# A change to a kernel

A Trainium2 kernel in raw Bass. Each change is traced through the code before it is run; then its result is given, and at the end why.

## The inputs

From the reference program:

~~~python
D_MODEL = 1024
BATCH = 1
SEQ = 512
DEPTH = 2
N_MEM = 256
HEAD_DIM = 64
ROPE_DIM = HEAD_DIM // 4
ROPE_THETA = 500000.0
RMS_EPS = 1e-6
N_TOK_HEADS = 12
N_MEM_HEADS = 4
MIX_WIDTH = (N_TOK_HEADS + N_MEM_HEADS) * HEAD_DIM
MEM_Q = N_MEM_HEADS * HEAD_DIM
D_FF = ((8 * D_MODEL // 3 + 255) // 256) * 256
Q_BLOCK = 128
DSA_KV_RANK = 128
DSA_NOPE = HEAD_DIM - ROPE_DIM
IDX_HEADS = 8
IDX_DIM = 64
DSA_TOPK_MAX = 256
DSA_COLS = [N_TOK_HEADS * HEAD_DIM, DSA_KV_RANK, ROPE_DIM,
            IDX_HEADS * IDX_DIM, IDX_DIM, IDX_HEADS, MEM_Q]
NSA_GROUPS = 2
NSA_HPG = N_TOK_HEADS // NSA_GROUPS
CMP_LEN = 32
CMP_STRIDE = 16
CMP_HIDDEN = 128
SLC_LEN = 64
SLC_TOP_MAX = 16
WIN = 512
NSA_Q_BLOCK = 64
FORCE_SCORE = 1e9
NSA_KV = NSA_GROUPS * HEAD_DIM
NSA_COLS = [N_TOK_HEADS * HEAD_DIM, NSA_KV, NSA_KV, NSA_KV, NSA_KV, NSA_KV, NSA_KV,
            N_TOK_HEADS * 3, MEM_Q]
N_A = (DEPTH + 1) // 2
N_B = DEPTH // 2
N_MIXERS = 2
N_GLA_LAYERS = (DEPTH + 1) // 2
def setup_inputs(seed=0):
    out = dict(first_inputs(seed))
    for name, value in second_inputs(seed + 1).items():
        if name != "x":
            out[name + "_2"] = value
    return out
def setup_inputs(seed=0):
    import zlib
    import numpy as np
    out = dict(_drawn_inputs(seed))
    spreads = {}
    factors = {'mem_norm': 8.0,
     'dsa_ckv_norm': 4.453,
     'nsa_cmp_pos_k': 64.0,
     'gla_b_gate_up_2': 8.0,
     'swa_sinks_2': 8.0,
     'ffn_norm': 3.913,
     'nsa_cmp_pos_v': 5.606,
     'nsa_cmp_k_w1': 4.038,
     'nsa_cmp_k_w2': 3.84}
    for name, (base, spread) in spreads.items():
        noise = np.random.default_rng([zlib.crc32(name.encode()), seed]).standard_normal(out[name].shape)
        drawn = base * np.exp(spread * noise) if base else spread * noise
        out[name] = __import__('jax').numpy.asarray(drawn.astype(out[name].dtype))
    for name, factor in factors.items():
        out[name] = (out[name] * factor).astype(out[name].dtype)
    return out
~~~

## The kernel

This version passes the check below. Parts that the changes do not touch are left out, as marked.

~~~python
from collections import namedtuple
from contextlib import ExitStack
import numpy as np
import concourse.bass as bass
from concourse import mybir
F32 = mybir.dt.float32
F32R = mybir.dt.float32r
BF16 = mybir.dt.bfloat16
I32 = mybir.dt.int32
ALU = mybir.AluOpType
ACT = mybir.ActivationFunctionType
AX = mybir.AxisListType
P = 128
SEQ, D, N_MEM, DEPTH = 512, 1024, 256, 2
KT = D // P
TT = SEQ // P
HD, ROPE = 64, 16
# ... lines 18 to 20 left out
FT = D_FF // P
HALF_FT = D_FF2 // P // 2
N_CMP = (SEQ - 32) // 16 + 1
CMP_PAIRS = 16
GLA_HEADS, GLA_CHUNK = 4, 64
N_CHUNK = SEQ // GLA_CHUNK
# ... lines 27 to 31 left out
RING = 4
RAW = 2
AHEAD = RING - 1
# ... lines 35 to 45 left out
def plan():
    jobs = [("kx", 1)] + [(f"qidx{j}", 1) for j in range(4)] + [("widxT", 0), ("ckv", 1), ("mk0.0", 1), ("ckvsum", 0), ("qmem0.0", 1)]
# ... lines 48 to 62 left out
    for stage, h in GLA_STAGES:
        jobs += {"gate": [(f"gg{h}", 1)], "keys": [(f"gket{h}", 0), (f"gatt{h}", 0)],
                 "turn": [(f"got{h}.{j}", 0) for j in range(2)]}.get(stage, [])
    for l in range(DEPTH):
        if l == 1:
# ... lines 68 to 80 stand in the diff
OWN = {f"{prefix}.{j}": 2 + j % 4 for prefix in ("cat0", "cat1", "scat") for j in range(KT)}
# ... lines 82 to 88 stand in the diff
NARROW = {"gates": 3 * TOK_HEADS, "glr": 16}
_chunks = _small = 0
for _name, _c in JOBS:
    CHUNK[_name], SMALL[_name] = _chunks, _small
    if _name not in OWN:
        JOB[_name] = len(JOB)
# ... lines 95 to 97 left out
INVERSES = [name for name, _ in JOBS if "inv" in name]
INVERSES.remove("meminv")
INVERSES[0:0] = ["inv.attn0", "inv.mem"]
for _late in ["inv.ffn0", "inv.attn1", "inv.ffn1", "inv.mixpre0", "inv.x"]:
    INVERSES.insert(INVERSES.index("inv.mixpost0"), _late)
INVERSES.insert(INVERSES.index("inv.mixpost1"), "inv.mixpre1")
# ... lines 104 to 109 stand in the diff
RESTS_BY_POOL = KT // 2
SCALED_BANK = {0: 6, 2: 7, 3: 6, 5: 4, 6: 5, 7: 7}
STAYING = [5, 6, 7]
# ... lines 113 to 116 left out
FIRST = {
         "mlppre0": "mup00.0", "mixpre1": "sk", "mlppre1": "mup10.0"}
SUMS = ["attn0", "mem", "ffn0", "attn1", "ffn1", "final", "mixpost0", "mlppre0", "mlppost0",
        "mixpre1", "mixpost1", "mlppre1", "mlppost1"]
SUMMED = ["mixpost0", "mlppost0", "mixpost1", "mlppost1"]
# ... lines 122 to 147 left out
SWA_START = [sum(P * len(key_tiles("swa", before)) for before in range(qt)) for qt in range(TT + 1)]
# ... lines 149 to 152 left out
def program(nc, A):
    with ExitStack() as ctx:
        def sb(name, shape, dt=F32, where=ctx):
            return where.enter_context(nc.sbuf_tensor(name, shape, dt))
        def sem(name):
            return ctx.enter_context(nc.semaphore(name))
# ... lines 159 to 166 left out
            k_dsa = [sb(f"k_dsa_{part}", [P, SEQ], F32R, s) for part in ("hi", "lo")]
# ... lines 168 to 197 left out
            k_nsa = [sb(f"k_nsa_{part}", [P, 4, SEQ], F32R, s) for part in ("hi", "lo")]
# ... lines 199 to 228 left out
            gla_hi = sb("gla_hi", [P, KT, SEQ], F32R, s)
# ... lines 230 to 247 left out
            gla_lo = sb("gla_lo", [P, KT, SEQ], F32R, s)
        with ExitStack() as s:
            sq_q = sb("sq_q", [P, KT, SEQ], where=s)
            sk = sb("sk", [P, SEQ], where=s)
            sv = sb("sv", [P, TT, 2, HD + 1], where=s)
            k_swa = [sb(f"k_swa_{part}", [P, 2, SEQ], F32R, s) for part in ("hi", "lo")]
# ... lines 254 to 262 left out
            mact_hi = sb("mact_hi", [P, HALF_FT, SEQ], F32R, s)
            mact_lo = sb("mact_lo", [P, HALF_FT, SEQ], F32R, s)
# ... lines 265 to 267 left out
            h_hi = sb("h_hi", [P, KT, SEQ], F32R, s)
            h_lo = sb("h_lo", [P, KT, SEQ], F32R, s)
# ... lines 270 to 273 left out
        tmp = sb("tmp", [P, 2, SEQ])
        sq = sb("sq", [P, 2, SEQ])
        sqacc = sb("sqacc", [P, SEQ])
# ... lines 277 to 281 left out
        ident = sb("ident", [P, P])
# ... lines 283 to 288 left out
        ones = sb("ones", [P, P])
        eps = sb("eps", [P, 1])
# ... lines 291 to 302 left out
        eps_out = sb("eps_out", [P, TT])
        both_halves = sb("both_halves", [P, NARROW["gates"]])
        root, inv_root = rinv[:, 0:TT], oscale[:, 0:TT]
# ... lines 306 to 309 left out
        bank = [ctx.enter_context(nc.psum_tensor(f"bank{b}", [P, SEQ], F32)) for b in range(8)]
# ... lines 311 to 342 left out
        def x_bank(k):
            return bank[2 + k][:, :]
        def scaled_bank(k):
# ... lines 346 to 351 stand in the diff
            else:
                eng.wait_ge(x_added, len(ADDED_BY_VECTOR) * b + ADDED_BY_VECTOR.index(k) + 1)
# ... lines 354 to 358 left out
        chunks_used = sem("chunks_used")
        small_done = sem("small_done")
        evacuated = [sem(f"evacuated{b}") for b in range(2)]
        consts_made = sem("consts_made")
        sq_done, sq_added = sem("sq_done"), sem("sq_added")
# ... lines 364 to 366 left out
        inverse_ready, root_ready = sem("inverse_ready"), sem("root_ready")
# ... lines 368 to 371 left out
        eps_made, halves_made = sem("eps_made"), sem("halves_made")
        gain_rounded, gain_split = sem("gain_rounded"), [sem("gain_split_even"), sem("gain_split_odd")]
        gained_sq_done, gained_sq_added = sem("gained_sq_done"), sem("gained_sq_added")
        x_normed, m_scaled = sem("x_normed"), sem("m_scaled")
# ... lines 376 to 381 stand in the diff
        dsa_masked = sem("dsa_masked")
        q1_scaled, mem_q_scaled = sem("q1_scaled"), sem("mem_q_scaled")
        cmp_scored, cmp_reduced, cmp_shifted, cmp_weighed = (sem("cmp_" + n) for n in ("scored", "reduced", "shifted", "weighed"))
        cmp_turned, cmp_moved, cmp_valued, cmp_inverted, cmp_out = (sem("cmp_" + n) for n in ("turned", "moved", "valued", "inverted", "out"))
# ... lines 386 to 410 left out
        def col(name, k=0):
            n = GAINS.index(name) * KT + k if name in GAINS else len(GAINS) * KT + EXTRA.index(name)
            return cols[:, n:n + 1]
        def wait_evacuated(eng, name, later=0):
            n = JOB[name]
            eng.wait_ge(evacuated[n % 2], n // 2 + 1 + later)
        def wait_product(eng, name, later=0):
            chunks = dict(JOBS)[name]
            if chunks:
                eng.wait_ge(chunks_used, CHUNK[name] + chunks + later)
            else:
                eng.wait_ge(small_done, SMALL[name] + 1)
        def of(name):
            return bank[OWN[name] if name in OWN else JOB[name] % 2]
# ... lines 425 to 493 left out
        def _(pool):
# ... lines 495 to 541 left out
            def shift_sink(head):
                pool.wait_ge(max_ready, UNIT0["swa"] + TT * (head + 1))
                if head >= 2:
                    pool.wait_ge(sink_ready, head - 1)
                nc.gpsimd.tensor_tensor(of_head(sink_shift, head), of_head(nmax, head), sinks[:, head:head + 1].to_broadcast([P, TT]),
# ... lines 547 to 561 stand in the diff
                for name in names:
                    end = CHUNK[FIRST[name]] + AHEAD
                    rests(start, end)
                    start = end
                    rests_behind(name)
                return start
            def index_scores(qt, between):
# ... lines 569 to 626 left out
        def _(pe):
            def bank_free(n, per=0, i=0):
                if per or n >= 2:
                    pe.wait_ge(evacuated[n % 2], n // 2 + per // 2 * i)
            def chunk_ready(t, per=0, i=0):
                pe.wait_ge(lo_ready, t + 1 + per * i)
            def three(out, w, xs, first, last, swap=False):
                (wh, wl), (xh, xl) = w, xs
                for n, (a, b) in enumerate(((wh, xh), (wh, xl), (wl, xh))):
                    if swap:
                        a, b = b, a
                    r = nc.tensor.matmul(out, a, b, start=first and n == 0, stop=last and n == 2)
                return r
# ... lines 640 to 666 stand in the diff
                    r = rest(k)
# ... lines 668 to 675 stand in the diff
            def add_scaled(post, k):
                pe.wait_ge(m_scaled, KT * SUMMED.index(post) + LAST_ORDER.index(k) + 1)
                nc.tensor.matmul(x_bank(k), ident[:, :], tmp[:, k % 2, :], start=False, stop=True).then_inc(x_summed, 1)
            def after_norm(out, t, xs, norm):
                for k in range(KT):
                    wh, wl = slot(t, k)
# ... lines 682 to 688 left out
            def slot(t, k, width=P):
                return (w_hi[:, t % RING, k * P:k * P + width], w_lo[:, t % RING, k * P:k * P + width])
# ... lines 691 to 770 left out
            def rounded(name, k):
                pe.wait_ge(gain_rounded, KT * GAINED.index(name) + k + 1)
# ... lines 773 to 1028 left out
            def up(prefix, tiles, norm):
                n0, t0 = JOB[f"{prefix}.0"], CHUNK[f"{prefix}.0"]
                def products(u, i=0):
                    bank_free(n0 + u, 4, i)
                    chunk_ready(t0 + u, 4, i)
                    out = bank[(n0 + u) % 2][:, :]
                    for k in range(KT):
# ... lines 1036 to 1042 stand in the diff
                    for u in range(4):
                        products(u, i)
            def up_late(prefix, tiles, norm):
                n0, t0 = JOB[f"{prefix}.0"], CHUNK[f"{prefix}.0"]
# ... lines 1047 to 1059 left out
                products(second, 1, range(KT // 2, KT)).then_inc(chunks_used, 1)
                for u in range(2, 4):
                    products(tile(u), u, range(KT)).then_inc(chunks_used, 1)
# ... lines 1063 to 1072 stand in the diff
                            chunk_ready(t, step * per_tile, i)
                            ks_ = min(KT, tiles - c * KT)
                            for k in range(ks_):
                                f = c * KT + k
                                if j == 0:
# ... lines 1078 to 1083 stand in the diff
            def memory_keys(l, j):
                pe.wait_ge(mem_rest if l else mem_split, KT)
# ... lines 1086 to 1182 left out
                    column_tile("ks", norm="attn1")
# ... lines 1184 to 1353 left out
            for stage, h in GLA_STAGES:
# ... lines 1355 to 1365 left out
                    gla_outputs(h)
                elif stage == "turn":
# ... lines 1368 to 1374 stand in the diff
                        if k == 6:
                            sum_late("mixpre1")
                        r = three(of("sq0")[:, :], slot(t, k), (h_hi[:, k, :], h_lo[:, k, :]), k == 0, k == KT - 1)
                    r.then_inc(chunks_used, 1)
# ... lines 1379 to 1405 left out
                        swa_scores(1, qt)
# ... lines 1407 to 1421 stand in the diff
                    begin_sum(k + 1)
                add_scaled("mlppost1", k)
        @block.scalar
        def _(act):
# ... lines 1426 to 1431 left out
            def split_ahead(t):
                while following[0] <= min(t + AHEAD, N_CHUNKS - 1):
                    split(following[0])
                    following[0] += 1
            def product(name, c=None):
                n = dict(JOBS)[name]
                if n:
                    split_ahead(CHUNK[name] + n - 1)
                wait_product(act, name)
# ... lines 1441 to 1443 left out
            def square(k, name, src, n=SEQ, **how):
                b = 9 * SUMS.index(name)
                if b or k >= 2:
                    act.wait_ge(sq_added, b + k if k >= 2 else b)
                nc.scalar.activation(square_of(name, k, n), src, ACT.Square, **how).then_inc(sq_done, 1)
# ... lines 1449 to 1459 stand in the diff
                rounded(1)
                gain(0)
                rounded(2)
                gain(1)
                rounded(3)
                rounded(4)
                gain(2)
                rounded(5)
                gain(3)
                rounded(6)
                rounded(7)
                for n, k in enumerate(STAYING):
                    act.wait_ge(post_split[0], (KT - RESTS_BY_POOL) * b + k - RESTS_BY_POOL + 1)
                    nc.scalar.activation(x[:, k, :], added_tile(k), ACT.Copy).then_inc(x_moved, 1)
                act.wait_ge(x_moved, len(STAYING) * (b + 1))
# ... lines 1475 to 1594 left out
            def loop(t0, steps, per, body):
                split_ahead(t0 - 1)
                over = t0 + per * steps + AHEAD > N_CHUNKS
                with act.Fori(0, steps - over) as i:
                    body(i, lambda u: split(t0 + u + AHEAD, per, i))
                following[0] = t0 + per * (steps - over) + AHEAD
                if over:
                    last = steps - 1
                    body(last, lambda u: split_ahead(t0 + per * last + u))
# ... lines 1604 to 1615 left out
            def up_relu(l, half):
                t0, n0 = CHUNK[f"mup{l}{half}.0"], JOB[f"mup{l}{half}.0"]
                c0 = 2 * FT + HALF_FT * (2 * l + half)
                def body(i, ahead):
                    for f in range(4):
                        ahead(f)
                        act.wait_ge(chunks_used, t0 + f + 1 + 4 * i)
                        act.wait_ge(act_made, c0 + f - 1 + 4 * i)
                        nc.scalar.activation(sq[:, f % 2, :], bank[(n0 + f) % 2][:, :], ACT.Relu).then_inc(relu_done, 1)
# ... lines 1625 to 1631 stand in the diff
                        for c in range(per_tile):
                            ahead(j * per_tile + c)
                        act.wait_ge(evacuated[(n0 + j) % 2], (n0 + j) // 2 + 1 + step // 2 * i)
                        act.wait_ge(sq_added, 9 * SUMS.index(name) + j + step * i)
                        tile = src[:, bass.ds(step * i + j, 1), :].rearrange("p a n -> p (a n)")
                        if name in ("attn1", "final"):
                            scale = gains_at(name, j + step * i) if name == "attn1" else both_gains[:, bass.ds(j + step * i, 1)]
                            nc.scalar.activation(h_hi[:, bass.ds(step * i + j, 1), :].rearrange("p a n -> p (a n)"), tile, ACT.Identity,
                                                 scale=scale).then_inc(gain_rounded, 1)
                        nc.scalar.activation(sq[:, j % 2, :], tile, ACT.Square).then_inc(sq_done, 1)
                        if name == "final":
# ... lines 1643 to 1649 stand in the diff
            for k in range(1, KT, 2):
                act.dma_start(x[:, k, :], A["xT"][:, k, :]).then_inc(x_in[k], 16)
# ... lines 1652 to 1908 left out
            for l in range(DEPTH):
# ... lines 1910 to 1936 left out
                call(ACT.Sqrt)
                for j in range(KT - 1):
# ... lines 1939 to 1959 stand in the diff
                        act.wait_ge(x_moved, len(STAYING) * len(FOLLOWED) + k + 1)
# ... lines 1961 to 1963 left out
        def _(dve):
# ... lines 1965 to 1971 left out
            def add_square(k, name, n=SEQ, per=0, i=0):
                b = SUMS.index(name)
                dve.wait_ge(sq_done, KT * b + k + 1 + per * i)
                dve.wait_ge(sq_added, 9 * b + k + 1 + per * i)
                acc = sum_tile(name)[:, 0:n]
                nc.vector.tensor_tensor(acc, acc, square_of(name, k, n), ALU.add).then_inc(sq_added, 1)
            def last_square_apart(name):
                dve.wait_ge(sq_added, 9 * SUMS.index(name) + KT)
                dve.sem_inc(sq_added, 1)
            def roots_on_diagonal(job, n=SEQ):
                a = n // P
                wait_evacuated(dve, job)
                nc.vector.reciprocal(inv_root[:, 0:a], root[:, 0:a]).then_inc(inverse_ready, 1)
# ... lines 1985 to 2197 left out
            def up_relu(l, half):
                n0, t0 = JOB[f"mup{l}{half}.0"], CHUNK[f"mup{l}{half}.0"]
                c0, r0 = 2 * FT + HALF_FT * (2 * l + half), HALF_FT * (2 * l + half)
                with dve.Fori(0, HALF_FT // 4) as i:
                    for f in range(4):
# ... lines 2203 to 2209 left out
                        nc.vector.tensor_tensor(mact_lo[:, j, :].rearrange("p a n -> p (a n)"), tmp[:, f % 2, :],
                                                mact_hi[:, j, :].rearrange("p a n -> p (a n)").bitcast(F32), ALU.subtract).then_inc(act_ready, 1)
            def down(prefix, per_tile, step_, name, dst, add):
                n0, t0 = JOB[f"{prefix}.0"], CHUNK[f"{prefix}.0"]
                zero_sum(name)
                if name == "final":
# ... lines 2216 to 2221 stand in the diff
                        ins = nc.vector.tensor_tensor(d, d, b, ALU.add) if add else nc.vector.tensor_copy(d, b)
                        ins.then_inc(evacuated[(n0 + j) % 2], 1)
                        if name in ("attn1", "final"):
# ... lines 2225 to 2227 left out
                            hi, lo = (part[:, bass.ds(step_ * i + j, 1), :].rearrange("p a n -> p (a n)") for part in (h_hi, h_lo))
# ... lines 2229 to 2486 left out
            for l in range(DEPTH):
                if l == 1:
# ... lines 2489 to 2523 left out
                    for head in range(-1, SWA_HEADS):
# ... lines 2525 to 2534 left out
                        elif head in (0, 1):
                            rest_of_queries("swa", last - 1, sq_q[:, last - 1, :], [head])
                        elif head in (2, 3):
# ... lines 2538 to 2578 stand in the diff
                                                       ALU.mult, ALU.subtract).then_inc(post_split[0], 1)
                def add_normed_last(name):
                    rstd = inverse(f"sum.{name}")
                    b = SUMMED.index(name)
                    for k in LAST_ORDER:
                        if k < BY_PE:
                            to = tmp[:, k % 2, :]
                            if k >= 2:
                                dve.wait_ge(x_summed, k - 1)
                        else:
                            to = gained[:, k - BY_PE, :] if k < KT - 1 else scaled_bank(k)
                        nc.vector.scalar_tensor_tensor(to, m[:, k, :], col(name, k), rstd, ALU.mult, ALU.mult).then_inc(m_scaled, 1)
# ... lines 2591 to 2597 stand in the diff
                        wait_product(dve, f"sum.mlppre{l}")
                        step(nc.vector.tensor_scalar(mean_sq[:, :], of(f"sum.mlppre{l}")[:, 0:TT], EPS, None, ALU.add))
# ... lines 2600 to 2606 stand in the diff
    k, n = w.shape
    pad = -n % P
# ... lines 2609 to 2655 left out
        for half in range(2):
# ... lines 2657 to 2660 left out
    inv = 500000.0 ** (-np.arange(0, ROPE, 2, dtype=np.float64) / ROPE)
# ... lines 2662 to 2664 left out
    half = ROPE // 2
# ... lines 2666 to 2683 left out
        for name, src in (("attn", "attn_norm"), ("ffn", "ffn_norm"), ("mem", "mem_norm"), ("mixpre", "ln_mix_pre_2"),
                          ("mixpost", "ln_mix_post_2"), ("mlppre", "ln_mlp_pre_2"), ("mlppost", "ln_mlp_post_2")):
# ... lines 2686 to 2707 left out
def build(nc, arrays):
    A = {n[3:]: nc.dram_tensor(n, a.shape, mybir.dt.from_np(a.dtype), kind="ExternalInput").ap() for n, a in arrays.items()}
    A["out"] = nc.dram_tensor("out", (KT, P, SEQ), F32, kind="ExternalOutput").ap()
# ... lines 2711 to 2719 left out
~~~

## The check

Each version is built for the chip and then run in the instruction-level simulator with its race detector on. The run must end, and the outputs must be finite and agree with the reference within bounds. A version can fail by a data race, a semaphore race, a deadlock, NaN or inf, wrong values, a read of memory that it has not written, or a refusal by the build. The simulator fills memory that was never written with NaN and refuses most reads of bytes that still belong to an earlier tile.

## Change 1, to the kernel above

~~~diff
--- before.py
+++ after.py
@@ -68,13 +68,13 @@
             jobs += [("sk", 1), ("sv", 1), ("sq0", 1), ("svT", 0)] + [(f"sq{j}", 1) for j in range(1, KT)]
             jobs += [(f"scat.{j}", 0) for j in range(KT)]
         jobs += [(f"mix{l}.{j}", 1) for j in range(KT)]
-        jobs += [(f"sum.mixpost{l}", 0)]
+        jobs += [(f"sum.mixpost{l}", 0), (f"sum.mixpost{l}.b", 0)]
         for half in range(2):
             jobs += [(f"mup{l}{half}.{j}", 1) for j in range(HALF_FT)]
             if half:
                 jobs += [(f"sum.mlppre{l}", 0)]
             jobs += [(f"mdown{l}{half}.{j}", 2) for j in range(KT)]
-        jobs += [(f"sum.mlppost{l}", 0)]
+        jobs += [(f"sum.mlppost{l}", 0)] + ([] if l else [(f"sum.mlppost{l}.b", 0)])
     return [j for job in jobs for j in ([job, (inverse_of(job[0]), 0)] if job[0].startswith("sum.") and
                                         "mlppre" not in job[0] else [job])]
 JOBS = plan()
@@ -82,7 +82,8 @@
 OWN["sq0"] = 2
 OWN["sq1"] = 3
 OWN.update({f"sum.mlppre{l}": 3 for l in range(DEPTH)})
-OWN.update({f"inv.{name}": 2 for name in ("mixpost0", "mlppost0", "mixpost1")})
+for _name in ("mixpost0", "mlppost0", "mixpost1"):
+    OWN.update({f"sum.{_name}": 3, f"sum.{_name}.b": 3, f"inv.{_name}": 2, f"inv.{_name}.b": 3})
 OWN.update({f"got{h}.1": 5 for h in range(4)}, gatt0=5)
 OWN.update({f"q0.{j}": 2 + j for j in range(6)}, dsa_k=2, dsa_v=3)
 JOB, CHUNK, SMALL = {}, {}, {}
@@ -104,6 +105,9 @@
 GAINED = ["attn0", "ffn0", "attn1", "ffn1", "mixpre0", "mlppre0", "mixpre1", "mlppre1"]
 AFTER_ADD = ["mlppre0", "mixpre1", "mlppre1"]
 FOLLOWED = {"mixpost0": "mlppre0", "mlppost0": "mixpre1", "mixpost1": "mlppre1"}
+HALVES = [slice(0, SEQ // 2), slice(SEQ // 2, SEQ)]
+HALF_ORDER = [0, 1, 2, 3, 4, 5, 7, 6]
+SECOND_HALF_BANK = 5
 BY_PE = KT // 2
 ADDED_BY_POOL = [1, 4]
 ADDED_BY_VECTOR = [0, 2, 3, 5, 6, 7]
@@ -346,6 +350,14 @@
             return bank[6 + k % 2][:, :]
         def added_tile(k):
             return bank[SCALED_BANK[k]][:, :] if k in STAYING else x[:, k, :]
+        def wait_half_added(eng, b, k):
+            by_vector = [k_ for k_ in HALF_ORDER if k_ in ADDED_BY_VECTOR]
+            if k in ADDED_BY_POOL:
+                eng.wait_ge(half_added_by_pool, len(ADDED_BY_POOL) * b + ADDED_BY_POOL.index(k) + 1)
+            else:
+                eng.wait_ge(half_added, len(ADDED_BY_VECTOR) * b + by_vector.index(k) + 1)
+        def of_half(kind, post, h):
+            return f"{kind}.{post}" + (".b" if h else "")
         def wait_added(eng, b, k):
             if k in ADDED_BY_POOL:
                 eng.wait_ge(x_added_by_pool, len(ADDED_BY_POOL) * b + ADDED_BY_POOL.index(k) + 1)
@@ -376,6 +388,9 @@
         x_added, x_summed, x_moved = sem("x_added"), sem("x_summed"), sem("x_moved")
         x_added_by_pool = sem("x_added_by_pool")
         post_split = [sem("post_split_vector"), sem("post_split_gpsimd")]
+        half_projected, half_squared, half_moved = sem("half_projected"), sem("half_squared"), sem("half_moved")
+        post_rooted, half_scaled, half_added = sem("post_rooted"), sem("half_scaled"), sem("half_added")
+        half_added_by_pool, half_rounded = sem("half_added_by_pool"), sem("half_rounded")
         ckv_normed, roped = sem("ckv_normed"), sem("roped")
         idx_ready, idx_relu, idx_weighed = sem("idx_ready"), sem("idx_relu"), sem("idx_weighed")
         idx_added, idx_chain, idx_summed = sem("idx_added"), sem("idx_chain"), sem("idx_summed")
@@ -547,15 +562,22 @@
                                         ALU.add).then_inc(sink_shifted, 1)
             def rests_behind(name):
                 b = AFTER_ADD.index(name)
-                def added(k):
-                    pool.wait_ge(m_scaled, KT * b + k + 1)
-                    nc.gpsimd.tensor_tensor(x[:, k, :], x[:, k, :], tmp[:, ADDED_BY_POOL.index(k), :], ALU.add).then_inc(x_added_by_pool, 1)
+                def added(h, k):
+                    if h:
+                        pool.wait_ge(m_scaled, KT * b + k + 1)
+                    else:
+                        pool.wait_ge(half_scaled, KT * b + HALF_ORDER.index(k) + 1)
+                    part = x[:, k, HALVES[h]]
+                    nc.gpsimd.tensor_tensor(part, part, tmp[:, ADDED_BY_POOL.index(k), HALVES[h]], ALU.add).then_inc(
+                        x_added_by_pool if h else half_added_by_pool, 1)
                 def rest_of(k):
                     pool.wait_ge(gain_made, RESTS_BY_POOL * b + k + 1)
                     nc.gpsimd.tensor_tensor(h_lo[:, k, :], gained[:, k, :], h_hi[:, k, :].bitcast(F32), ALU.subtract).then_inc(post_split[1], 1)
-                added(1)
+                added(0, 1)
+                added(0, 4)
+                added(1, 1)
                 rest_of(0)
-                added(4)
+                added(1, 4)
                 for k in range(1, RESTS_BY_POOL):
                     rest_of(k)
             def norms(start, names):
@@ -640,27 +662,33 @@
             def filler(n, out):
                 for _ in range(n):
                     nc.tensor.matmul(out[:, 0:3 * P], ident_b[:, :], masks_b[:, :], start=True, stop=True)
-            def two_after_post(names, norm):
+            def two_after_post(names, norm, between):
                 b, tiles = AFTER_ADD.index(norm), [(CHUNK[name], of(name)[:, :]) for name in names]
                 for name in names:
                     bank_free(JOB[name])
                     chunk_ready(CHUNK[name])
-                filler(16, tiles[0][1])
-                def rounded_part(k):
-                    rounded(norm, k)
+                def rounded_part(h, k):
+                    if h:
+                        rounded(norm, k)
+                    else:
+                        pe.wait_ge(half_rounded, KT * b + HALF_ORDER.index(k) + 1)
                     for t, out in tiles:
-                        wh, wl = slot(t, k)
-                        nc.tensor.matmul(out, wh, h_hi[:, k, :], start=k == 0, stop=False)
-                        nc.tensor.matmul(out, wl, h_hi[:, k, :], start=False, stop=False)
+                        for n, w in enumerate(slot(t, k)):
+                            nc.tensor.matmul(out[:, HALVES[h]], w, h_hi[:, k, HALVES[h]], start=h == 0 and k == 0 and n == 0,
+                                             stop=False, skip_group_check=True)
                 def rest(k):
                     if k < RESTS_BY_POOL:
                         pe.wait_ge(post_split[1], RESTS_BY_POOL * b + k + 1)
                     else:
                         pe.wait_ge(post_split[0], (KT - RESTS_BY_POOL) * b + k - RESTS_BY_POOL + 1)
                     t, out = tiles[0]
-                    return nc.tensor.matmul(out, slot(t, k)[0], h_lo[:, k, :], start=False, stop=k == KT - 1)
+                    return nc.tensor.matmul(out, slot(t, k)[0], h_lo[:, k, :], start=False, stop=k == KT - 1, skip_group_check=True)
+                for n, k in enumerate(HALF_ORDER):
+                    rounded_part(0, k)
+                    if n in between:
+                        between[n]()
                 for k in range(KT):
-                    rounded_part(k)
+                    rounded_part(1, k)
                     if k in (2, 5):
                         rest(k // 3)
                 for k in range(2, KT):
@@ -668,8 +696,52 @@
                 r.then_inc(chunks_used, 1)
                 t, out = tiles[1]
                 for k in range(KT):
-                    r = nc.tensor.matmul(out, slot(t, k)[0], h_lo[:, k, :], start=False, stop=k == KT - 1)
+                    r = nc.tensor.matmul(out, slot(t, k)[0], h_lo[:, k, :], start=False, stop=k == KT - 1, skip_group_check=True)
                 r.then_inc(chunks_used, 1)
+            def tile_in_halves(post, name, hi, lo, tiles, between):
+                t, b = CHUNK[name], SUMMED.index(post)
+                bank_free(JOB[name])
+                if b:
+                    pe.wait_ge(x_moved, len(STAYING) * b)
+                for h, out in enumerate((of(name), bank[SECOND_HALF_BANK])):
+                    for f in range(tiles):
+                        if h == 0 and f % KT == 0:
+                            chunk_ready(t + f // KT)
+                        if h and f in between:
+                            between[f]()
+                        r = three(out[:, HALVES[h]], slot(t + f // KT, f % KT), (hi[:, f, HALVES[h]], lo[:, f, HALVES[h]]),
+                                  f == 0, f == tiles - 1)
+                    if h == 0:
+                        r.then_inc(half_projected, 1)
+                r.then_inc(chunks_used, dict(JOBS)[name])
+            def sums_of_whole_tiles(post):
+                out, first = of(f"sum.{post}"), post.startswith("mlppost")
+                if first:
+                    pe.wait_ge(eps_made, int(post[-1]) + 1)
+                    for a in range(TT):
+                        nc.tensor.matmul(out[:, a:a + 1], ident[:, :], eps_out[:, a:a + 1], start=a == 0, stop=False, skip_group_check=True)
+                pe.wait_ge(sq_added, 9 * SUMS.index(post) + KT)
+                for a in range(TT):
+                    nc.tensor.matmul(out[:, a:a + 1], sqacc[:, a * P:(a + 1) * P], ones[:, 0:1], start=a == 0 and not first,
+                                     stop=False, skip_group_check=True)
+            def sums_of_half(post, h):
+                out = of(f"sum.{post}")
+                if h:
+                    pe.wait_ge(sq_done, KT * SUMS.index(post) + KT)
+                    pe.wait_ge(post_rooted, 2 * SUMMED.index(post) + 1)
+                else:
+                    pe.wait_ge(half_squared, SUMMED.index(post) + 1)
+                for a in (2 * h, 2 * h + 1):
+                    r = nc.tensor.matmul(out[:, a:a + 1], sq[:, 1, a * P:(a + 1) * P], ones[:, 0:1], start=False, stop=True, skip_group_check=True)
+                r.then_inc(small_done, 1)
+            def spread_half(post, h):
+                job = of_half("inv", post, h)
+                pe.wait_ge(inverse_ready, INVERSES.index(job) + 1)
+                for a in (2 * h, 2 * h + 1):
+                    r = nc.tensor.transpose(of(job)[:, a * P:(a + 1) * P], inv_root[:, a:a + 1].to_broadcast([P, P]), ident[:, :])
+                r.then_inc(small_done, 1)
+            def sums_then_spread(post, sums, spread):
+                return {sums: lambda: sums_of_half(post, 1), spread: lambda: spread_half(post, 1)}
             def begin_sum(k):
                 pe.wait_ge(gain_rounded, KT * GAINED.index("mlppre1") + KT)
                 nc.tensor.matmul(x_bank(k), ident[:, :], x[:, k, :], start=True, stop=False)
@@ -1036,7 +1108,7 @@
                         r = three(out, slot(t0 + u, k), (h_hi[:, k, :], h_lo[:, k, :]), k == 0, k == KT - 1)
                     r.then_inc(chunks_used, 1)
                 if norm:
-                    two_after_post([f"{prefix}.0", f"{prefix}.1"], norm)
+                    two_after_post([f"{prefix}.0", f"{prefix}.1"], norm, sums_then_spread(norm.replace("mlppre", "mixpost"), 2, 6))
                     for u in range(2, 4):
                         products(u)
                 with pe.Fori(1 if norm else 0, tiles // 4) as i:
@@ -1063,10 +1135,10 @@
                 with pe.Fori(1, tiles // 4) as i:
                     for u in range(4):
                         products(tile(u, i), u, range(KT)).then_inc(chunks_used, 1)
-            def down(prefix, hi, lo, tiles, per_tile, step, before):
+            def down(prefix, hi, lo, tiles, per_tile, step, before, apart=None):
                 n0, t0 = JOB[f"{prefix}.0"], CHUNK[f"{prefix}.0"]
-                with pe.Fori(0, KT // step) as i:
-                    for j in range(step):
+                def round_of_tiles(i, js):
+                    for j in js:
                         bank_free(n0 + j, step, i)
                         for c in range(per_tile):
                             t = t0 + j * per_tile + c
@@ -1078,6 +1150,21 @@
                                     pe.wait_ge(act_ready, before + f + 1)
                                 r = three(bank[(n0 + j) % 2][:, :], slot(t, k), (hi[:, f, :], lo[:, f, :]), f == 0, f == tiles - 1)
                             r.then_inc(chunks_used, 1)
+                with pe.Fori(0, KT // step - bool(apart)) as i:
+                    round_of_tiles(i, range(step))
+                if apart:
+                    last = KT // step - 1
+                    for j in range(step - 1):
+                        bank_free(n0 + j, step, last)
+                        for f in range(tiles):
+                            t = t0 + j * per_tile + step * per_tile * last + f // KT
+                            if f % KT == 0:
+                                chunk_ready(t)
+                            r = three(bank[(n0 + j) % 2][:, :], slot(t, f % KT), (hi[:, f, :], lo[:, f, :]), f == 0, f == tiles - 1)
+                            if f % KT == KT - 1:
+                                r.then_inc(chunks_used, 1)
+                    tile_in_halves(apart, f"{prefix}.{KT - 1}", hi, lo, tiles,
+                                   {2: lambda: sums_of_whole_tiles(apart), 3: lambda: sums_of_half(apart, 0), 5: lambda: spread_half(apart, 0)})
             pe.sem_inc(transposed, 2)
             pe.sem_inc(pv_done, 2)
             pe.wait_ge(consts_made, 1)
@@ -1368,7 +1455,7 @@
                     gla_turn(h)
             for l in range(DEPTH):
                 if l == 1:
-                    two_after_post(["sk", "sv"], "mixpre1")
+                    two_after_post(["sk", "sv"], "mixpre1", sums_then_spread("mlppost0", 4, 6))
                     t = CHUNK["sq0"]
                     chunk_ready(t)
                     for k in range(KT):
@@ -1407,15 +1494,20 @@
                     for head in range(SWA_HEADS - 1):
                         swa_round(head)
                     swa_concat()
-                for j in range(l, KT):
+                for j in range(l, KT - 1):
                     column_tile(f"mix{l}.{j}", (h_hi, h_lo) if l else (gla_hi, gla_lo), gla=not l and not j)
-                sum_post(f"mixpost{l}")
+                def first_half_sums(post=f"mixpost{l}"):
+                    sums_of_whole_tiles(post)
+                    sums_of_half(post, 0)
+                tile_in_halves(f"mixpost{l}", f"mix{l}.{KT - 1}", *((h_hi, h_lo) if l else (gla_hi, gla_lo)), KT,
+                               {1: first_half_sums, 4: lambda post=f"mixpost{l}": spread_half(post, 0)})
                 for half in range(2):
                     up(f"mup{l}{half}", HALF_FT, None if half else f"mlppre{l}")
                     if half:
                         sum_squares(f"mlppre{l}")
-                    down(f"mdown{l}{half}", mact_hi, mact_lo, HALF_FT, 2, 2, 2 * FT + HALF_FT * (2 * l + half))
-                sum_post(f"mlppost{l}")
+                    down(f"mdown{l}{half}", mact_hi, mact_lo, HALF_FT, 2, 2, 2 * FT + HALF_FT * (2 * l + half),
+                         "mlppost0" if half and not l else None)
+            sum_post("mlppost1")
             begin_sum(0)
             for k in range(BY_PE):
                 if k + 1 < BY_PE:
@@ -1449,11 +1541,23 @@
             def deviation(job, **how):
                 product(job)
                 nc.scalar.activation(root[:, :], of(job)[:, 0:TT], ACT.Sqrt, **how).then_inc(evacuated[JOB[job] % 2], 1)
-            def round_gained(name):
+            def square_half(h, post, src, **how):
+                act.wait_ge(sq_added, 9 * SUMS.index(post) + KT - 1)
+                nc.scalar.activation(sq[:, 1, HALVES[h]], src, ACT.Square, **how).then_inc(sq_done if h else half_squared, 1)
+            def root_half(h, post, **how):
+                job = of_half("sum", post, h)
+                wait_product(act, job)
+                nc.scalar.activation(root[:, 2 * h:2 * h + 2], of(job)[:, 2 * h:2 * h + 2], ACT.Sqrt, **how).then_inc(post_rooted, 1)
+            def round_gained(name, between):
                 b = AFTER_ADD.index(name)
+                for n, k in enumerate(HALF_ORDER):
+                    wait_half_added(act, b, k)
+                    nc.scalar.activation(h_hi[:, k, HALVES[0]], added_tile(k)[:, HALVES[0]], ACT.Identity, scale=col(name, k)).then_inc(half_rounded, 1)
+                    if n in between:
+                        between[n]()
                 def rounded(k):
                     wait_added(act, b, k)
-                    nc.scalar.activation(h_hi[:, k, :], added_tile(k), ACT.Identity, scale=col(name, k)).then_inc(gain_rounded, 1)
+                    nc.scalar.activation(h_hi[:, k, HALVES[1]], added_tile(k)[:, HALVES[1]], ACT.Identity, scale=col(name, k)).then_inc(gain_rounded, 1)
                 def gain(k):
                     nc.scalar.activation(gained[:, k, :], x[:, k, :], ACT.Identity, scale=col(name, k)).then_inc(gain_made, 1)
                 rounded(0)
@@ -1625,7 +1729,7 @@
                         act.wait_ge(act_made, c0 + f + 1 + 4 * i)
                         nc.scalar.activation(mact_hi[:, bass.ds(4 * i + f, 1), :].rearrange("p a n -> p (a n)"), tmp[:, f % 2, :], ACT.Copy).then_inc(act_rounded, 1)
                 loop(t0, HALF_FT // 4, 4, body)
-            def down(prefix, per_tile, step, name, src):
+            def down(prefix, per_tile, step, name, src, apart=False):
                 t0, n0 = CHUNK[f"{prefix}.0"], JOB[f"{prefix}.0"]
                 def body(i, ahead):
                     for j in range(step):
@@ -1643,7 +1747,17 @@
                             act.wait_ge(gained_sq_added, j + 1 + step * i)
                             nc.scalar.activation(tmp[:, j % 2, :], tile, ACT.Square,
                                                  scale=cols[:, bass.ds(GAINS.index("final") * KT + j + step * i, 1)]).then_inc(gained_sq_done, 1)
-                loop(t0, KT // step, step * per_tile, body)
+                if not apart:
+                    loop(t0, KT // step, step * per_tile, body)
+                    return
+                loop(t0, KT // step - 1, step * per_tile, body)
+                for j in range(KT - step, KT):
+                    split_ahead(t0 + (j + 1) * per_tile - 1)
+                    wait_evacuated(act, f"{prefix}.{j}")
+                    if j < KT - 1:
+                        square(j, name, src[:, j, :])
+                    else:
+                        square_half(0, name, src[:, j, HALVES[0]])
             act.sem_inc(probs_ready, 2)
             act.sem_inc(probT_ready[0], 1)
             act.dma_start(cols[:, :], A["cols"]).then_inc(cols_in, 16)
@@ -1939,21 +2053,29 @@
                     split_ahead(CHUNK[f"mix{l}.{j}"])
                     wait_evacuated(act, f"mix{l}.{j}")
                     square(j, f"mixpost{l}", m[:, j, :])
-                name = f"mix{l}.{KT - 1}"
-                product(name)
+                name, post = f"mix{l}.{KT - 1}", f"mixpost{l}"
+                split_ahead(CHUNK[name])
                 biased = {"bias": col("swa_b_out", KT - 1)} if l else {}
-                square(KT - 1, f"mixpost{l}", of(name)[:, :], **biased)
-                deviation(f"sum.mixpost{l}", bias=eps[:, 0:1])
-                round_gained(f"mlppre{l}")
+                act.wait_ge(half_projected, SUMMED.index(post) + 1)
+                square_half(0, post, of(name)[:, HALVES[0]], **biased)
+                root_half(0, post, bias=eps[:, 0:1])
+                def second_square():
+                    wait_product(act, name)
+                    square_half(1, post, bank[SECOND_HALF_BANK][:, HALVES[1]], **biased)
+                round_gained(f"mlppre{l}", {0: second_square, 4: lambda: root_half(1, post, bias=eps[:, 0:1])})
                 for half in range(2):
                     up_relu(l, half)
-                    down(f"mdown{l}{half}", 2, 2, *((f"mlppost{l}", m) if half else (f"mlppre{l}", x)))
-                deviation(f"sum.mlppost{l}")
+                    down(f"mdown{l}{half}", 2, 2, *((f"mlppost{l}", m) if half else (f"mlppre{l}", x)), apart=half and not l)
                 if l == 0:
-                    round_gained("mixpre1")
+                    root_half(0, "mlppost0")
+                    def second_square():
+                        act.wait_ge(half_moved, SUMMED.index("mlppost0") + 1)
+                        square_half(1, "mlppost0", m[:, KT - 1, HALVES[1]])
+                    round_gained("mixpre1", {6: second_square, 7: lambda: root_half(1, "mlppost0")})
                     for k in range(KT):
                         square(k, "mixpre1", x[:, k, :])
                 else:
+                    deviation("sum.mlppost1")
                     for k in range(BY_PE):
                         act.wait_ge(x_summed, k + 1)
                         move_x(k)
@@ -2216,6 +2338,12 @@
                     nc.vector.memset(spare[:, :], 0.0).then_inc(gained_sq_added, 2)
                 def tiles(i, last=False):
                     for j in range(step_):
+                        if last and name in FOLLOWED and j == step_ - 1:
+                            dve.wait_ge(half_projected, SUMMED.index(name) + 1)
+                            part = dst[:, KT - 1, HALVES[0]]
+                            nc.vector.tensor_tensor(part, part, bank[(n0 + j) % 2][:, HALVES[0]], ALU.add).then_inc(evacuated[(n0 + j) % 2], 1)
+                            last_square_apart(name)
+                            continue
                         b = bank[(n0 + j) % 2][:, :]
                         d = dst[:, bass.ds(step_ * i + j, 1), :].rearrange("p a n -> p (a n)")
                         dve.wait_ge(chunks_used, t0 + (j + 1) * per_tile + step_ * per_tile * i)
@@ -2538,41 +2666,70 @@
                             rest_of_queries("swa", last, sq_q[:, last, :], [head - 2])
                     concat("scat", 2)
                 zero_sum(f"mixpost{l}")
-                for j in range(KT):
+                def out_of_bank(j, to, src):
+                    if l == 0:
+                        return nc.vector.tensor_copy(to, src)
+                    return nc.vector.tensor_scalar(to, src, col("swa_b_out", j), None, ALU.add)
+                for j in range(KT - 1):
                     name = f"mix{l}.{j}"
                     wait_product(dve, name)
-                    if j == KT - 1:
-                        dve.wait_ge(sq_done, KT * SUMS.index(f"mixpost{l}") + KT)
-                    if l == 0:
-                        ins = nc.vector.tensor_copy(m[:, j, :], of(name)[:, :])
-                    else:
-                        ins = nc.vector.tensor_scalar(m[:, j, :], of(name)[:, :], col("swa_b_out", j), None, ALU.add)
-                    ins.then_inc(evacuated[JOB[name] % 2], 1)
-                    if j < KT - 1:
-                        add_square(j, f"mixpost{l}")
+                    out_of_bank(j, m[:, j, :], of(name)[:, :]).then_inc(evacuated[JOB[name] % 2], 1)
+                    add_square(j, f"mixpost{l}")
+                name = f"mix{l}.{KT - 1}"
+                dve.wait_ge(half_squared, SUMMED.index(f"mixpost{l}") + 1)
+                out_of_bank(KT - 1, m[:, KT - 1, HALVES[0]], of(name)[:, HALVES[0]]).then_inc(evacuated[JOB[name] % 2], 1)
                 last_square_apart(f"mixpost{l}")
-                def add_normed_before(name):
+                def second_half_out(post=f"mixpost{l}"):
+                    dve.wait_ge(sq_done, KT * SUMS.index(post) + KT)
+                    out_of_bank(KT - 1, m[:, KT - 1, HALVES[1]], bank[SECOND_HALF_BANK][:, HALVES[1]]).then_inc(half_moved, 1)
+                def second_half_in():
+                    wait_product(dve, f"mdown01.{KT - 1}")
+                    part = m[:, KT - 1, HALVES[1]]
+                    nc.vector.tensor_tensor(part, part, bank[SECOND_HALF_BANK][:, HALVES[1]], ALU.add).then_inc(half_moved, 1)
+                def add_normed_before(name, projection, second_half, moved_at, inverted_at):
                     follow, b = FOLLOWED[name], SUMMED.index(name)
-                    roots_on_diagonal(f"sum.{name}")
-                    wait_product(dve, f"inv.{name}")
-                    rstd = of(f"inv.{name}")[:, :]
-                    def scaled(k):
+                    by_vector = [k for k in HALF_ORDER if k in ADDED_BY_VECTOR]
+                    def inverted(h):
+                        dve.wait_ge(post_rooted, 2 * b + h + 1)
+                        nc.vector.reciprocal(inv_root[:, 2 * h:2 * h + 2], root[:, 2 * h:2 * h + 2]).then_inc(inverse_ready, 1)
+                    def scaled(h, k):
+                        of_tokens, done = HALVES[h], (half_added, x_added)[h]
                         if k in ADDED_BY_POOL:
-                            to = tmp[:, ADDED_BY_POOL.index(k), :]
+                            to = tmp[:, ADDED_BY_POOL.index(k), of_tokens]
                         else:
-                            to = bank[SCALED_BANK[k]][:, :]
+                            to = bank[SCALED_BANK[k]][:, of_tokens]
                             if k in (3, 7):
-                                dve.wait_ge(x_added, len(ADDED_BY_VECTOR) * b + {3: 1, 7: 2}[k])
-                        nc.vector.scalar_tensor_tensor(to, m[:, k, :], col(name, k), rstd, ALU.mult, ALU.mult).then_inc(m_scaled, 1)
-                    def added(k):
-                        dve.wait_ge(m_scaled, KT * b + k + 1)
-                        if b and k == STAYING[0]:
+                                dve.wait_ge(done, len(ADDED_BY_VECTOR) * b + {3: 1, 7: 2}[k])
+                            if h == 0 and SCALED_BANK[k] == SECOND_HALF_BANK:
+                                dve.wait_ge(half_moved, b + 1)
+                        nc.vector.scalar_tensor_tensor(to, m[:, k, of_tokens], col(name, k), of(of_half("inv", name, h))[:, of_tokens],
+                                                       ALU.mult, ALU.mult).then_inc(m_scaled if h else half_scaled, 1)
+                    def added(h, k):
+                        of_tokens = HALVES[h]
+                        if h:
+                            dve.wait_ge(m_scaled, KT * b + k + 1)
+                        else:
+                            dve.wait_ge(half_scaled, KT * b + HALF_ORDER.index(k) + 1)
+                        if b and h == 0 and k == STAYING[0]:
                             dve.wait_ge(x_moved, len(STAYING) * b)
-                        nc.vector.tensor_tensor(added_tile(k), x[:, k, :], bank[SCALED_BANK[k]][:, :], ALU.add).then_inc(x_added, 1)
+                        nc.vector.tensor_tensor(added_tile(k)[:, of_tokens], x[:, k, of_tokens], bank[SCALED_BANK[k]][:, of_tokens],
+                                                ALU.add).then_inc(x_added if h else half_added, 1)
+                    inverted(0)
+                    wait_product(dve, of_half("inv", name, 0))
+                    wait_evacuated(dve, projection)
+                    for ks, k in (((0, 1), 0), ((2, 3), 2), ((4,), 3), ((5,), 5), ((7,), 7), ((6,), 6)):
+                        for k_ in ks:
+                            scaled(0, k_)
+                        added(0, k)
+                        if k == moved_at:
+                            second_half()
+                        if k == inverted_at:
+                            inverted(1)
+                    wait_product(dve, of_half("inv", name, 1))
                     for ks, k in (((0, 1), 0), ((2, 3), 2), ((4,), 3), ((5, 6), 5), ((7,), 6), ((), 7)):
                         for k_ in ks:
-                            scaled(k_)
-                        added(k)
+                            scaled(1, k_)
+                        added(1, k)
                     for k in range(RESTS_BY_POOL, KT):
                         dve.wait_ge(gain_rounded, KT * GAINED.index(follow) + k + 1)
                         nc.vector.scalar_tensor_tensor(h_lo[:, k, :], added_tile(k), col(follow, k), h_hi[:, k, :].bitcast(F32),
@@ -2591,7 +2748,7 @@
                     dve.wait_ge(m_scaled, KT * (b + 1))
                     dve.wait_ge(x_moved, len(STAYING) * len(FOLLOWED))
                     nc.vector.tensor_tensor(x[:, KT - 1, :], x[:, KT - 1, :], scaled_bank(KT - 1), ALU.add).then_inc(x_added, 1)
-                add_normed_before(f"mixpost{l}")
+                add_normed_before(f"mixpost{l}", f"mix{l}.{KT - 1}", second_half_out, 3, 5)
                 for half in range(2):
                     up_relu(l, half)
                     if half:
@@ -2600,7 +2757,7 @@
                         nc.vector.scalar_tensor_tensor(eps_out[:, :], mean_sq[:, :], EPS, mean_sq[:, :], ALU.mult, ALU.mult).then_inc(eps_made, 1)
                     down(f"mdown{l}{half}", 2, 2, f"mlppost{l}" if half else f"mlppre{l}", m, half == 1)
                 if l == 0:
-                    add_normed_before("mlppost0")
+                    add_normed_before("mlppost0", f"mdown01.{KT - 1}", second_half_in, 7, 6)
                 else:
                     add_normed_last("mlppost1")
 def by_columns(w):
~~~

### Trace

1. Hunks in order.
 - plan(): `.b` jobs added for sum.mixpost0/1 and sum.mlppost0.
 - OWN: these sums go to bank 3, first inverses to bank 2, `.b` inverses to bank 3.
 - Constants: HALVES, HALF_ORDER = [0,1,2,3,4,5,7,6], SECOND_HALF_BANK = 5.
 - Helpers wait_half_added and of_half; eight new semaphores.
 - Pool: rests_behind adds tiles 1 and 4 by halves of `tmp` and `x`.
 - PE: two_after_post by halves with `between`; tile_in_halves, sums_of_whole_tiles, sums_of_half and spread_half; `up` passes closures; `down` gains `apart`; the second layer's head and the mix and mdown calls change.
 - ACT: square_half, root_half, round_gained by halves, `down(apart)`, layer loop.
 - DVE: a half move for mdown01.7, the mix loop ends at tile 6, add_normed_before by halves, calls.

2. Job numbering. The sums are in OWN, so they take no JOB number, and mup00.0 and mup00.1 follow mix0.7 directly. mup00.1 therefore shares mix0.7's bank and mup00.0 shares mix0.6's. `bank_free(JOB[name])` waits for evacuated counts covering both. DVE counts mix0.7 after `half_squared`, so the ACT read of the first half is over too. Closed.

3. small_done order. JOBS gives sum, inv, sum.b, inv.b. PE issues sums_of_half(0), spread_half(0), and then, from two_after_post, sums_of_half(1) at n=2 (n=4 after mlppost0) and spread_half(1) at n=6. The order is the same. inverse_ready follows the same order in INVERSES, with inverted(0) then inverted(1).

4. Square counters, with b9 = 9*SUMS.index. zero_sum gives b9+1 and tile 5 gives b9+7. square_half waits for `9 * ... + KT - 1` = b9+7, so sq slot 1 is free. last_square_apart waits for b9+8 and lifts the count to b9+9; sums_of_whole_tiles waits for b9+8, so sqacc holds tiles 0..6. Tile 7 enters by sq[:,1]. half_squared covers half 0 and sq_done = 8*idx+8 covers half 1. Counts agree.

5. PSUM bits. In two_after_post `start` is true only at h=0, k=0, n=0. It clears the whole bank's bits (PSUM page of the Trainium skill), so the first h=1 write to columns 256..511 overwrites and later ones add. The removed filler wrote only scratch values. In bank 3, columns 0..3 start once at a=0; inv.b fills columns 256..511 only after `inverse_ready`, which follows post_rooted. The bits do not break a sum.

6. Could the mixpost0 stage cycle? PE's n=2 sum needs sq_done from ACT's second_square, placed after n=0 and needing only chunks_used. ACT's root at n=4 needs that sum. DVE's inverted(1) after k=5 needs the root. PE's n=6 spread needs inverted(1) and half_rounded 7. Pool's added(0,4) needs half_scaled 5. No cycle here.

7. Bank sharing in that stage. DVE scaled(1,6) writes bank 5, columns 256..511; ACT's n=7 round reads bank 5, columns 0..255. DVE's last cross-engine order is inv.b, issued by PE after half_rounded 7, that is after k=7 and not k=6. Nothing printed orders the two for mixpost. The bytes are disjoint. DVE first performs scaled(1,0), (1,1), added, (1,2), (1,3), added, (1,4), added, (1,5), while ACT's short read starts straight after half_added 6. A bank collision is possible by rule, though overlap in time is unlikely. After mlppost0, root_half(1) comes after ACT's n=7 and orders them.

8. Now `down` for mdown01, with t0 its first chunk, two chunks per tile and tile 7 using chunks t0+14 and t0+15. On ACT, `loop(t0, KT // step - 1, step * per_tile, body)` runs three trips of four chunks and leaves following = t0+12+3 = t0+15. For j=6, split_ahead(t0+13) splits up to t0+16. That slot belonged to t0+12, which PE counts in the ordinary way at `f % KT == KT - 1`. This trip proceeds.

9. j=7: `split_ahead(t0 + (j + 1) * per_tile - 1)` = split_ahead(t0+15), which runs `while following[0] <= min(t + AHEAD, N_CHUNKS - 1)` through t0+18. The cap does not help, since sk, sv, sq and later jobs follow. Chunk t0+17 reuses t0+13's slot, which is free after tile 6. Chunk t0+18 reuses the slot of t0+14, by `w_hi[:, t % RING, ...]` with RING = 4. Can that slot be free yet?

10. On PE, tile_in_halves counts both chunks only at the end: `r.then_inc(chunks_used, dict(JOBS)[name])`, +2 after the last f of h=1. Until then chunks_used stays at t0+14, while releasing chunk t0+14 means t0+15. The h=1 pass reads chunk t0+14 again for f=0..7. Before f=3 it calls sums_of_half(apart, 0), which does `pe.wait_ge(half_squared, SUMMED.index(post) + 1)` = 2.

11. Who supplies half_squared 2? Only ACT's `square_half(0, name, src[:, j, HALVES[0]])`, issued after split_ahead(t0+15) on the same in-order queue. ACT thus waits for t0+14's slot; PE stands at f=3 waiting for half_squared and will not reach the +2. Neither ends. split()'s own wait is in left-out lines; ring reuse requires such a wait, and without it ACT would overwrite weights that PE still reads at f=3..7, which would be a race instead.

12. Could another engine break the cycle? DVE needs only half_projected, evacuates half 0 and then waits for post_rooted, which is behind ACT. Pool runs `rests` up to CHUNK["sk"]+AHEAD, so it also needs the split of t0+18. Neither raises chunks_used.

13. Does the mix tile share the problem? It has one chunk T; ACT's split_ahead(T) goes through T+3, whose slot was T-1's, counted at tile 6. It passes, which isolates the cycle to the two-chunk tile.

14. Remaining places. Bank 5 in mlppost0 is guarded by `x_moved`. k=6 of half 0 waits for half_moved before bank 5 is overwritten. New operands are fp32 or float32r, in PSUM or SBUF, and Pool touches only SBUF.

15. Weighing. The unordered bank 5 pair of step 7 comes earlier in the program but only as a possibility of timing. The cycle of steps 9 to 11 occurs on every schedule, given the ring's reuse wait. The forecast is that the run stops in mdown01's last tile, with ACT at the split of chunk t0+18 and PE at half_squared. The lesser alternative is a race.

Verdict before the run: it deadlocks (chance of passing: 10 in 100).

### Result

The version failed with a data race.

~~~text
PsumBankConflict: PSUM bank conflict (core 0): DVE WRITE(bank5) and the earlier Activation READ(bank5) both use PSUM bank 5, partitions 0-31, and nothing orders them: the earlier instruction is Activation instruction #1027 and engine DVE is only synchronized with Activation instructions through #1026.
Prior Instruction I-12857 : ACT Activation wait:S[half_added]>=6 out=[dt.float32r@h_hi_set+3072:[[4096, 128], [1, 256]]] in=[dt.float32@bank5_set:[[512, 128], [1, 256]], 0, dt.float32@cols_set+94:[[145, 128], [1, 1]], 0] func=ActivationFunctionType.Identity  update:S[half_rounded]++1
Current Instruction I-16681 : DVE TensorScalarPtr out=[dt.float32@bank5_set+256:[[512, 128], [1, 256]]] in=[dt.float32@m_set+3328:[[4096, 128], [1, 256]], dt.float32@cols_set+78:[[145, 128], [1, 1]], dt.float32@bank3_set+256:[[512, 128], [1, 256]]] op0=AluOpType.mult reverse0=False op1=AluOpType.mult reverse1=False apply_transpose=False is_tensor_scalar_addr=False is_scalar_tensor_tensor=True is_tensor_tensor_scan=False negate_second_output=False  update:S[m_scaled]++1
~~~

## Trying a fix

Step 7 found it: DVE I-16681 is scaled(1, 6), bank5 columns 256 on; Activation #1027, I-12857, is the n=7 round, and DVE knows ACT through #1026. DVE must wait for the eighth `half_rounded`. The cycle of steps 9 to 11 lies later and needs a later split.

~~~diff
--- before.py
+++ after.py
@@ -1753,5 +1753,5 @@
                 loop(t0, KT // step - 1, step * per_tile, body)
                 for j in range(KT - step, KT):
-                    split_ahead(t0 + (j + 1) * per_tile - 1)
+                    split_ahead(t0 + min((j + 1) * per_tile - 1, (KT - 1) * per_tile))
                     wait_evacuated(act, f"{prefix}.{j}")
                     if j < KT - 1:
@@ -2069,4 +2069,5 @@
                 if l == 0:
                     root_half(0, "mlppost0")
+                    split_ahead(CHUNK["sk"] - 1)
                     def second_square():
                         act.wait_ge(half_moved, SUMMED.index("mlppost0") + 1)
@@ -2703,4 +2704,6 @@
                             if h == 0 and SCALED_BANK[k] == SECOND_HALF_BANK:
                                 dve.wait_ge(half_moved, b + 1)
+                            if h and SCALED_BANK[k] == SECOND_HALF_BANK:
+                                dve.wait_ge(half_rounded, KT * (b + 1))
                         nc.vector.scalar_tensor_tensor(to, m[:, k, of_tokens], col(name, k), of(of_half("inv", name, h))[:, of_tokens],
                                                        ALU.mult, ALU.mult).then_inc(m_scaled if h else half_scaled, 1)
~~~

The new wait orders all eight first-half rounds before scaled(1, 6); ACT's eighth needs only first-half adds and an earlier root, so no cycle arises. ACT now squares and roots the first half before splitting t0+18, which lets PE finish tile 7 and raise `chunks_used`. That split still precedes Pool's adds, whose preceding `rests` need it. The risk is a left-out wait in split or a later fault that was hidden, such as another bank pair. Chance of passing: 69 in 100.

The patched version passed the check.

The run confirms that the patched version, not run on a chip, has no unordered bank pair and ends. The `half_rounded` wait cures the fault; in mlppost0 `root_half(1)` already gave that order. The split of t0+18 now comes after the first root. No run tested the change to the splits alone, and its need rests on `split`'s left-out wait. "only first-half adds and an earlier root" is false: `second_square` also precedes the eighth round.

## Why change 1 failed

The deciding rule is in the PSUM page of the Trainium skill: two engines on one bank and quadrant need an order, even at disjoint columns. Before the change each post wrote bank 5 with whole tiles only, and ACT read it only after the scaled tile and then the sum were written. The next post waited on `x_moved` before it added tile 5.

The second fault, which no run showed, has its own rule: an engine must not wait to refill a ring slot before it gives the signal that the slot's reader needs to finish with it. Before the change PE counted each chunk of mdown01's last tile as it finished it, so ACT could split ahead first.

On a chip a simultaneous access raises PSUM_COLLISION and can corrupt data. Nine DVE instructions stand between the spread's wait and this write, while ACT's read is ready earlier, so overlap looks unlikely. It is not guaranteed absent, and not run.

The trace in hindsight. Step 7 found the exact pair and the missing order, but called it only a possibility because "overlap in time is unlikely". Step 15 ranked it below the cycle with "only as a possibility of timing". The detector asks for an order, not for an overlap, so the pair is met on any schedule. It also comes in mixpost0, long before mdown01. The trace's own count, PE released at `half_rounded` 7 against the eighth round, already showed this.

The cycle of steps 9 to 11 was never reached, so no run shows it. The printed counts support it, but `split`'s own wait is unprinted. The patched version lacks the cycle: before the square, tile 7 now asks for t0+14, which splits through t0+17 into t0+13's slot, free after tile 6. The split of t0+18 follows the first root, when PE can finish tile 7. It stays ahead of ACT's rounds because, as step 12 says, Pool needs t0+18 before its adds.

To carry over. When a tile's work is split into column halves that stay in one PSUM bank, check that each engine's access to one half is ordered, before or after, against every other engine's access to the other half in the same bank and quadrant. Count the semaphore value the chain really carries, and treat a missing order as a failure of this check even where overlap looks unlikely.
